# A change to a kernel

A Trainium2 kernel in raw Bass. Each change is traced through the code before it is run; then its result is given, and at the end why.

## The inputs

From the reference program:

~~~python
D_MODEL = 1024
BATCH = 1
SEQ = 512
DEPTH = 1
DEC_BATCH = 1
DEC_SEQ = 32
PAST_LEN = 256
CHUNK = 64
Q_BLOCK = 128
HG_HEADS = 4
HG_KDIM = 128
HG_VDIM = 128
HG_WIDTH = HG_HEADS * HG_KDIM
FOX_HEADS = 8
FOX_HEAD_DIM = 64
FOX_WIDTH = FOX_HEADS * FOX_HEAD_DIM
MIX_WIDTH = HG_WIDTH + FOX_WIDTH
IN_SPLITS = [HG_WIDTH, 2 * HG_WIDTH, 3 * HG_WIDTH, 4 * HG_WIDTH,
             4 * HG_WIDTH + FOX_WIDTH, 4 * HG_WIDTH + 2 * FOX_WIDTH, 4 * HG_WIDTH + 3 * FOX_WIDTH]
IN_COLS = 4 * HG_WIDTH + 3 * FOX_WIDTH + FOX_HEADS
N_EXPERTS = 16
N_GROUPS = 4
EXPERTS_PER_GROUP = N_EXPERTS // N_GROUPS
TOP_K = 2
D_EXPERT = 512
N_MOD = 6
FOX_F_BIAS_INIT = 3.0
EPS = 1e-6
kernel_name = 'hybrid_hgrn2_fox_moe_stream_step'
_drawn_inputs = setup_inputs
def setup_inputs(seed: int = 0) -> dict:
    key = jax.random.key(seed)
    ks = jax.random.split(key, 24)
    f32 = jnp.float32
    def nrm(k, shape, scale=1.0):
        return jax.random.normal(k, shape, f32) * scale
    d_in = D_MODEL ** -0.5
    return {
        'x_prompt': nrm(ks[0], (BATCH, SEQ, D_MODEL)),
        'x_sample': nrm(ks[1], (DEC_BATCH, DEC_SEQ, D_MODEL)),
        'cache_fox_k': nrm(ks[2], (DEPTH, DEC_BATCH, PAST_LEN, FOX_HEADS, FOX_HEAD_DIM)),
        'cache_fox_v': nrm(ks[3], (DEPTH, DEC_BATCH, PAST_LEN, FOX_HEADS, FOX_HEAD_DIM)),
        'cache_fox_logf': jax.nn.log_sigmoid(FOX_F_BIAS_INIT + nrm(ks[4], (DEPTH, DEC_BATCH, PAST_LEN, FOX_HEADS))),
        'state_hgrn': nrm(ks[5], (DEPTH, DEC_BATCH, HG_HEADS, HG_KDIM, HG_VDIM), 0.5),
        'c_prompt': nrm(ks[6], (BATCH, D_MODEL)),
        'c_sample': nrm(ks[7], (DEC_BATCH, D_MODEL)),
        'norm_mix_gain': 1.0 + nrm(ks[8], (DEPTH, D_MODEL), 0.02),
        'norm_ffn_gain': 1.0 + nrm(ks[9], (DEPTH, D_MODEL), 0.02),
        'w_ada': nrm(ks[10], (DEPTH, D_MODEL, N_MOD * D_MODEL), 0.5 * d_in),
        'b_ada': nrm(ks[11], (DEPTH, N_MOD * D_MODEL), 0.02),
        'w_in': nrm(ks[12], (DEPTH, D_MODEL, IN_COLS), d_in),
        'hg_lower_bounds': nrm(ks[13], (DEPTH, HG_WIDTH), 0.1),
        'hg_norm_gain': 1.0 + nrm(ks[14], (DEPTH, HG_WIDTH), 0.02),
        'fox_f_bias': FOX_F_BIAS_INIT + nrm(ks[15], (DEPTH, FOX_HEADS), 0.1),
        'fox_out_gain': 1.0 + nrm(ks[16], (DEPTH, FOX_WIDTH), 0.02),
        'w_out': nrm(ks[17], (DEPTH, MIX_WIDTH, D_MODEL), MIX_WIDTH ** -0.5),
        'w_router': nrm(ks[18], (D_MODEL, N_EXPERTS), d_in),
        'b_router': nrm(ks[19], (N_EXPERTS,), 0.01),
        'w_exp_gate': nrm(ks[20], (DEPTH, N_EXPERTS, D_MODEL, D_EXPERT), d_in),
        'w_exp_up': nrm(ks[21], (DEPTH, N_EXPERTS, D_MODEL, D_EXPERT), d_in),
        'w_exp_down': nrm(ks[22], (DEPTH, N_EXPERTS, D_EXPERT, D_MODEL), D_EXPERT ** -0.5),
        'final_norm_gain': 1.0 + nrm(ks[23], (D_MODEL,), 0.02),
    }
def setup_inputs(seed=0):
    import zlib
    import numpy as np
    out = dict(_drawn_inputs(seed))
    spreads = {}
    factors = {'state_hgrn': 8.0,
     'hg_norm_gain': 28.959,
     'fox_out_gain': 16.862,
     'final_norm_gain': 8.467,
     'norm_ffn_gain': 4.035}
    for name, (base, spread) in spreads.items():
        noise = np.random.default_rng([zlib.crc32(name.encode()), seed]).standard_normal(out[name].shape)
        drawn = base * np.exp(spread * noise) if base else spread * noise
        out[name] = jnp.asarray(drawn.astype(out[name].dtype))
    for name, factor in factors.items():
        out[name] = (out[name] * factor).astype(out[name].dtype)
    return out
~~~

## The kernel

This version passes the check below. Parts that the changes do not touch are left out, as marked.

~~~python
from contextlib import ExitStack
import concourse.bass as bass
from concourse import mybir
F32 = mybir.dt.float32
I32 = mybir.dt.int32
ALU = mybir.AluOpType
ACT = mybir.ActivationFunctionType
AX = mybir.AxisListType
P = 128
D = 1024
KT = D // P
SEQ, NDEC, PAST = 512, 32, 256
TOK = SEQ + NDEC
HALF = TOK // 2
NTILE = 5
ROWS = [P] * 4 + [NDEC]
HGH, HW = 4, 512
FH, FD = 8, 64
NE, NG, EPG = 16, 4, 4
DE = 512
FT = DE // P
ET = 32
CAPT = (TOK + ET - 1) // ET
MAXT = 2 * NE + 2 * TOK // ET
QD = D // 4
# ... lines 26 to 33 left out
def bcast(ap, parts):
    return ap.partition_broadcast(parts)
def build(nc, a, out):
    ctx = ExitStack()
    with ctx:
        def sb(name, shape, dt=F32):
            return ctx.enter_context(nc.sbuf_tensor(name, shape, dt))
        def sem(name):
            return ctx.enter_context(nc.semaphore(name))
        W = sb("weights", [P, 12 * SLOT])
        x = sb("x", [P, NTILE, D])
        hT = sb("hT", [P, KT, TOK])
        R = sb("R", [P, 18560])
        ident = sb("ident", [P, P])
        cpad = sb("cpad", [P, KT, 32])
        st = sb("stats", [P, 160])
        bank = [ctx.enter_context(nc.psum_tensor(f"bank{i}", [P, 512], F32)) for i in range(8)]
        def view(t, off, *shape):
            n = 1
            for s in shape:
                n *= s
            v = t[:, off:off + n]
            if len(shape) == 2:
                v = v.rearrange("p (a b) -> p a b", b=shape[1])
            if len(shape) == 3:
                v = v.rearrange("p (a b c) -> p a b c", b=shape[1], c=shape[2])
            return v
        hflat = hT[:, :, :].rearrange("p k t -> p (k t)")
# ... lines 62 to 82 left out
        S = view(W, WA + 6656, HGH, P)
# ... lines 84 to 123 left out
        mod_d = dram("mod_d", (2, 6 * D))
# ... lines 125 to 129 left out
        def grp(name, b, eng):
            where[name] = len(plan)
            plan.append((name, b, eng))
# ... lines 133 to 159 left out
        for step, after in reversed(list(zip(range(-1, NTILE), (1, 4, 6, 8, 10, 11)))):
# ... lines 161 to 215 left out
                grp(f"r{i - 2}1", 1, "act")
        for i in (3, 4):
            grp(f"r{i}0", 0, "act")
# ... lines 219 to 225 stand in the diff
        count = {"act": 0, "dve": 0}
        for name, b, eng in plan:
            count[eng] += 1
            rank[name] = (eng, count[eng])
            before[name] = last.get(b)
            last[b] = name
        def filled(eng, name):
            eng.wait_ge(pe_done, where[name] + 1)
        def taken(eng, name):
            who, n = rank[name]
            eng.wait_ge(read_out[who], n)
        order = {"act": [], "dve": []}
        def read(eng, name, ins):
            assert rank[name] == (eng, len(order[eng]) + 1), name
            order[eng].append(name)
            ins.then_inc(read_out[eng], 1)
# ... lines 242 to 284 left out
        s_x2 = sem("x2_half_ready")
# ... lines 286 to 296 left out
        s_rd = sem("routing_ready")
# ... lines 298 to 301 left out
        def vlink(dve, ins):
            steps["dve"] += 1
            ins.then_inc(s_dv, 1)
            dve.wait_ge(s_dv, steps["dve"])
        def alink(act, ins):
            steps["act"] += 1
            ins.then_inc(s_ac, 1)
            act.wait_ge(s_ac, steps["act"])
# ... lines 310 to 331 left out
        for r, first in enumerate(("hT00", "hf00", "fk0")):
            for k in range(KT):
                lastuse[f"ada{r}_{k}"] = first if k < (2 if r == 0 else 4) else f"ada{r}"
# ... lines 335 to 355 left out
        s_gu = sem("gate_up_done")
        s_sil = sem("silu_done")
        s_he = sem("hidden_ready")
# ... lines 359 to 364 stand in the diff
        XT = view(R, 768, KT, ET)
        hs = view(R, 1024, P)
        he = view(R, 1152, FT, ET)
        heT = view(R, 1280, FT, ET)
        ysb = view(R, 1408, 2 * QD)
        T0 = 4 * D
        prb = view(R, T0, NTILE, NE)
        sel = view(R, T0 + 80, NTILE, NE)
        msk6 = view(R, 5904, NTILE + 1, NE)
# ... lines 374 to 376 left out
        gts = view(R, T0 + 240, NTILE, NE)
        t80 = [view(R, T0 + 320 + 80 * n, NTILE, NE) for n in range(6)]
        g20 = [view(R, T0 + 800 + 20 * n, NTILE, NG) for n in range(8)]
        brt = view(R, T0 + 960, NE)
        s5 = [view(R, T0 + 992 + 8 * n, NTILE) for n in range(6)]
        gA, gB = view(R, T0 + 912, NTILE), view(R, T0 + 920, NTILE)
        tri = view(R, T0 + 1072, P)
        ones = view(R, T0 + 1200, P)
        tf = [view(R, T0 + 1328 + 16 * n, NE) for n in range(4)]
        cnt_i = view(R, T0 + 1392, NE).bitcast(I32)
        ntile_i = view(R, T0 + 1408, NE).bitcast(I32)
        base_i = view(R, T0 + 1424, NE + 3).bitcast(I32)
# ... lines 389 to 391 left out
        quarter = view(R, T0 + 1443, 1)
        quarter_out = view(R, T0 + 1051, 1)
# ... lines 394 to 396 left out
        dst_r = view(R, T0 + 976, 2 * NTILE)
        dst_t = view(R, T0 + 1056, 2 * NTILE)
        entry = view(R, T0 + 1464, 2 * NTILE, 2)
# ... lines 400 to 417 stand in the diff
        s_out = [sem(f"y_out{i}") for i in range(2)]
        wg = a["w_exp_gate"].rearrange("l e (p k) f -> p (l e) k f", p=P)
        wu = a["w_exp_up"].rearrange("l e (p k) f -> p (l e) k f", p=P)
        wd = a["w_exp_down"].rearrange("l e (p k) f -> p (l e) k f", p=P)
        wmem = [(W, 0), (W, 6 * SLOT), (R, 18560 - 6 * SLOT)]
        def wexp(par):
            t, b = wmem[par]
            return (view(t, b, KT, DE), view(t, b + 2 * SLOT, KT, DE), view(t, b + 4 * SLOT, FT, D))
# ... lines 426 to 428 left out
        def load_piece(sp, par, place, e, piece, two_before):
# ... lines 430 to 432 left out
            src = (wg, wu, wd)[piece // 2][:, bass.ds(e, 1), :, :].rearrange("p o k f -> p (o k) f")
            ks = dst.shape[1] // 2
            ks = slice((piece % 2) * ks, (piece % 2 + 1) * ks)
            sp.dma_start(dst[:, ks, :], src[:, ks, :]).then_inc(s_we[par][place % 2], 16)
        def load_x(sp):
            for i in range(4):
                sp.dma_start(x[:, i, :], a["x_prompt"][0, i * P:(i + 1) * P, :]).then_inc(s_x[i], 16)
            sp.dma_start(x[0:NDEC, 4, :], a["x_sample"][0]).then_inc(s_x[4], 16)
        @block.sync
        def _(sp):
# ... lines 443 to 447 left out
            for name, _, _ in ring:
# ... lines 449 to 459 left out
                elif name.startswith("wo"):
                    k = int(name[2])
                    sp.dma_start(wslot(name, D), w_out[:, 2 * k:2 * k + 2, :]).then_inc(s_w[s], 16)
# ... lines 463 to 465 left out
            def first_pieces(e, places, pieces):
                for place, piece in zip(places, pieces):
                    load_piece(sp, e, place, e, piece, recent.pop(0))
                    recent.append((s_we[e][place % 2], 16 * (place // 2 + 1)))
# ... lines 470 to 476 left out
            sp.wait_ge(s_x2, 2 * NTILE)
            first_pieces(1, (2, 3), (2, 3))
            filled(sp, "lg")
            first_pieces(1, (4, 5), (4, 5))
            both(sp, s_h2w)
# ... lines 482 to 489 stand in the diff
                done = sp.value_load(base_i[0:1, bass.ds(e - 2, 1)], min_val=1, max_val=MAXT)
                for piece in range(6):
                    if piece == 0:
                        sp.wait_ge(s_gu, done)
                        sp.sem_inc(s_released, 1)
                    if piece == 4:
                        sp.wait_ge(s_yd, done + 1)
                        sp.sem_inc(s_released, 1)
# ... lines 498 to 502 left out
            with sp.Fori(1, NE // 3) as three:
                for par in range(3):
                    next_expert(par, three * 3 + par, three)
            next_expert(0, NE - 1, NE // 3)
            pairs = sp.value_load(base_i[0:1, NE + 1:NE + 2], min_val=NE, max_val=MAXT // 2)
            for n in range(2):
                sp.wait_ge(s_yst[n], pairs * 16)
                sp.sem_inc(s_released, 1)
            def load_y(i):
# ... lines 512 to 524 stand in the diff
            sp.wait_ge(s_lout, 32)
            sp.wait_ge(s_sout, 32)
        @block.gpsimd
        def _(pool):
            g = nc.gpsimd
            plink(pool, g.memset(st[:], 0.0))
            plink(pool, g.memset(st[:, 126:127], EPS))
            plink(pool, g.memset(ident[:], 0.0))
            g.affine_select(ident[:], ident[:], [[-1, P]], ALU.not_equal, 1.0, base=0,
# ... lines 534 to 539 left out
            def bias_rows(r):
                for gi in range(2):
                    pool.dma_start(badd[gi:gi + 97:32, :], bada[r]).then_inc(s_badd, 16)
            def mod_rows(r):
                taken(pool, f"ada{r}")
                for gi in range(2):
                    pool.dma_start(mod_d[gi, r * SLOT:(r + 1) * SLOT].rearrange("(j n) -> j n", j=4),
                                   msb[gi:gi + 97:32, :]).then_inc(s_modw, 16)
# ... lines 548 to 550 left out
            pool.dma_start(hgain, bcast(a["hg_norm_gain"][0], P)).then_inc(s_small, 16)
# ... lines 552 to 589 left out
            pool.dma_start(out["fox_logf_sample"][0, 0], lfo[0:NDEC, 4, :]).then_inc(s_lout, 16)
            pool.dma_start(ck_d, cf[0:8, 0:SEQ]).then_inc(s_ckw, 16)
            pool.dma_start(cks_d, cf[0:8, SEQ:SEQ + PAST + NDEC]).then_inc(s_ckw, 16)
# ... lines 593 to 597 left out
            pool.dma_start(ckB.rearrange("p h t -> p (h t)"), bcast(ck_d.rearrange("h t -> (h t)"), P)).then_inc(s_ckr, 16)
# ... lines 599 to 607 left out
            pool.dma_start(ckS[0:NDEC].rearrange("p h t -> p (h t)"),
                           bcast(cks_d.rearrange("h t -> (h t)"), NDEC)).then_inc(s_ckr, 16)
            pool.dma_start(fgain, bcast(a["fox_out_gain"][0], P)).then_inc(s_ckr, 16)
# ... lines 611 to 628 left out
            for gi in range(2):
                n = P if gi == 0 else NDEC
                pool.dma_start(mod1[0:n, gi, :], bcast(mod_d[gi, SLOT:2 * SLOT], n)).then_inc(s_mod1, 16)
                pool.dma_start(mod2[0:n, gi, :], bcast(mod_d[gi, 4 * D:5 * D], n)).then_inc(s_mod1, 16)
            pool.dma_start(ngain, bcast(a["norm_ffn_gain"][0], P)).then_inc(s_mod1, 16)
# ... lines 634 to 638 left out
            pool.dma_start(brt, bcast(a["b_router"], P)).then_inc(s_brt, 16)
# ... lines 640 to 654 left out
            def residual(i):
                n = ROWS[i]
                pool.wait_ge(s_x[i], 32)
                for c in range(2):
                    taken(pool, f"y{i}{c if i < 4 else 0}")
                    xs = x[0:n, i, c * 512:(c + 1) * 512]
                    g.tensor_tensor(xs, xs, gt[c][0:n, :], ALU.add).then_inc(s_x2, 1)
            def shift_h2(i):
                n, gi = ROWS[i], i // 4
                pool.wait_ge(s_h2a, i + 1)
                g.tensor_tensor(h2[i][0:n, :], h2[i][0:n, :], mod1[0:n, gi, D:2 * D], ALU.add).then_inc(s_h2, 1)
# ... lines 666 to 673 left out
            pool.dma_start(h2_d[SEQ:TOK, :], h2[4][0:NDEC, :]).then_inc(s_h2w[0], 16)
            pool.wait_ge(s_rd, 1)
            later_pairs = pool.value_load(base_i[0:1, NE + 2:NE + 3], min_val=NE - 1, max_val=MAXT // 2 - 1)
# ... lines 677 to 680 left out
            def gather(par):
                pool.sem_inc(s_begun, 1)
# ... lines 683 to 685 left out
            def scatter(par):
                pool.sem_inc(s_begun, 1)
                pool.indirect_dma_start(y_quarters, bass.IndirectOffsetOnAxis(ap=scatter_rows[par], axis=0),
                                        ysb[:, par * QD:(par + 1) * QD], None,
                                        bounds_check=last_y, oob_is_err=False).then_inc(s_yst[par], 16)
            for n in range(2):
                g.tensor_copy(gather_rows[n], tseq[:, n, 0:1]).then_inc(s_idx, 1)
                pool.wait_ge(s_idx, n + 1)
                gather(n)
            def next_gather(u, par):
                pool.wait_ge(s_xs, u * 2 + (par + 1))
                g.tensor_copy(gather_rows[par], tseq[:, bass.ds(u * 2 + (par + 2), 1), 0]).then_inc(s_idx, 1)
            def next_scatter(u, par):
                if not isinstance(u, int):
                    pool.wait_ge(s_yst[par], u * 16)
                g.tensor_copy(scatter_rows[par], tseq[:, bass.ds(u * 2 + par, 1), 1]).then_inc(s_idx, 1)
                pool.wait_ge(s_ye, u * 2 + (par + 2))
# ... lines 703 to 713 left out
            with pool.Fori(1, later_pairs) as u:
# ... lines 715 to 721 left out
            for par in range(2):
                next_scatter(later_pairs, par)
                pool.wait_ge(s_idx, later_pairs * 4 + (par + 5))
                scatter(par)
# ... lines 726 to 735 stand in the diff
            filled(act, "cT")
            act.wait_ge(s_cpad, 1)
            A.copy(gainT, bank[0][:, 16:24])
            read("act", "cT", A.activation(cpad[:, :, 0:2].rearrange("p k g -> p g k"),
                                           bank[0][:, 0:16].rearrange("p (g k) -> p g k", g=2), ACT.Silu))
            act.wait_ge(s_ident, 1)
            for i in range(NTILE):
# ... lines 743 to 746 left out
                A.activation(h1[0][0:n, :], x[0:n, i, :], ACT.Square, accum_out=st[0:n, i:i + 1]).then_inc(s_ss, 1)
            for i in range(NTILE):
                n = ROWS[i]
                for c in range(2):
                    filled(act, f"hT{i}{c}")
                    read("act", f"hT{i}{c}", A.copy(hT[:, 4 * c:4 * c + 4, i * P:i * P + n],
# ... lines 753 to 755 left out
            for k in range(4):
                for gi, ts in ((0, slice(0, SEQ)), (1, slice(SEQ, TOK))):
                    ins = A.activation(hT[:, k, ts], hT[:, k, ts], ACT.Identity, bias=modT[:, gi, k:k + 1],
                                       scale=modT[:, gi, KT + k:KT + k + 1])
# ... lines 760 to 774 left out
            for h in range(HGH):
# ... lines 776 to 778 left out
                A.activation(ex, ex, ACT.Ln, bias=1.0).then_inc(s_ln, 1)
                act.wait_ge(s_kx, h + 1)
                A.activation(kk[:, h, :], fr, ACT.Exp).then_inc(s_kk, 1)
# ... lines 782 to 795 left out
            def exp_levels(i):
                n = ROWS[i]
                for lv in levels(n):
                    seen["lv"] += 1
                    act.wait_ge(s_lv, seen["lv"])
                    A.activation(X[i % 2][:, lv, :, 0:n], X[i % 2][:, lv, :, 0:n], ACT.Exp).then_inc(s_le, 1)
            def exp_ends(i):
                n = ROWS[i]
                act.wait_ge(s_ke, i + 1)
                A.activation(E[i % 2][:, :, 0:n], bb[:, :, i * P:i * P + n], ACT.Exp).then_inc(s_le, 1)
                A.activation(kE[i % 2][:, :, 0:n], kE[i % 2][:, :, 0:n], ACT.Exp).then_inc(s_le, 1)
# ... lines 807 to 809 left out
            A.activation(ssel[0:8, 0:TOK], ssel[0:8, 0:TOK], ACT.Ln, bias=1.0).then_inc(s_ln, 1)
# ... lines 811 to 813 left out
            for item in schedule:
# ... lines 815 to 819 left out
                if item[0] == "hgrn":
                    i = item[1]
                    if i >= 0:
# ... lines 823 to 830 left out
                        for h in range(HGH):
                            A.activation(squares[0:n, h, :], bank[4][0:n, h * P:(h + 1) * P],
                                         ACT.Square, accum_out=st[0:n, 10 + 4 * i + h:11 + 4 * i + h]).then_inc(s_sq, 1)
                    if i + 2 < NTILE:
                        exp_ends(i + 2)
            def fox_squares(n_q):
# ... lines 837 to 841 left out
                A.activation(osq[0:n, :], foxo[0:n, q, :], ACT.Square, accum_out=st[0:n, 80 + n_q:81 + n_q]).then_inc(s_fq, 1)
            for kind, n_q, q, c in fox:
# ... lines 844 to 847 left out
                if kind == "s":
# ... lines 849 to 852 left out
                    for h in (2 * c, 2 * c + 1):
                        taken(act, f"s{q}{h}")
                        sums = 60 + 8 * (n_q % 2) + h
                        A.activation(pp[buf + h % 2][0:n, 0:L], pp[buf + h % 2][0:n, 0:L], ACT.Exp, bias=st[0:n, 50 + h:51 + h], scale=-1.0,
                                     accum_out=st[0:n, sums:sums + 1]).then_inc(s_pexp, 1)
                if kind == "t":
                    filled(act, f"t{q}{2 * c}")
                    src = bank[4][:, :].rearrange("p (a b) -> p a b", a=4)
# ... lines 861 to 869 left out
            for i in range(NTILE):
# ... lines 871 to 874 left out
                read("act", f"m{i}0", A.copy(hT[:, 0:4, i * P:i * P + n],
                                             bank[(0, 2)[i % 2]][:, :].rearrange("p (k t) -> p k t", k=4)[:, :, 0:n]))
            def square_x2(i):
                n = ROWS[i]
                act.wait_ge(s_x2, 2 * i + 2)
                A.activation(h2[i][0:n, :], x[0:n, i, :], ACT.Square, accum_out=st[0:n, 90 + i:91 + i]).then_inc(s_x2q, 1)
            def h2_turned(i):
# ... lines 882 to 884 left out
                for c in range(2):
                    filled(act, f"r{i}{c}")
                    read("act", f"r{i}{c}", A.copy(h2T[i % 2][:, 4 * c:4 * c + 4, 0:n],
# ... lines 888 to 891 left out
                h2_turned(i)
                if i + 2 < NTILE:
                    square_x2(i + 2)
# ... lines 895 to 940 stand in the diff
            lb = bank[2][:, 0:NTILE * NE].rearrange("p (n e) -> p n e", e=NE)
            vlink(dve, V.tensor_copy(prb[:, 0:4, :], lb[:, 0:4, :]))
            read("dve", "lg", V.tensor_copy(prb[0:NDEC, 4, :], lb[0:NDEC, 4, :]))
# ... lines 944 to 951 left out
            vlink(dve, V.tensor_tensor(sel, prb, brt.unsqueeze(1).broadcast_to([P, NTILE, NE]), ALU.add))
            def ranks(values, rk):
                n = values.shape[1]
                greater, equal = (c[:, 0:n] for c in cmps)
                other, own = (values.unsqueeze(d).broadcast_to([P, n, EPG, EPG]) for d in (2, 3))
                V.tensor_tensor(greater, other, own, ALU.is_gt)
                vlink(dve, V.tensor_tensor(equal, other, own, ALU.is_equal))
                vlink(dve, V.tensor_tensor(equal, equal, before4.unsqueeze(1).broadcast_to([P, n, EPG, EPG]), ALU.mult))
# ... lines 960 to 981 left out
            pb = bank[3][:, 0:NTILE * NE].rearrange("p (n e) -> p n e", e=NE)
            read("dve", "pos", V.tensor_tensor(t80[2], pb, tf[3].unsqueeze(1).broadcast_to([P, NTILE, NE]), ALU.add))
# ... lines 984 to 992 left out
            V.tensor_copy(quarter, quarter_i)
            vlink(dve, V.tensor_copy(dst_t, tile_i))
            vlink(dve, V.scalar_tensor_tensor(dst_r, dst_t, -float(ET), dst, ALU.mult, ALU.add))
            V.tensor_scalar(quarter_out, quarter, float(32 * TOK), None, ALU.add)
            V.tensor_tensor(row_hot, iota_r.unsqueeze(1).broadcast_to([P, 2 * NTILE, P]),
                            dst_r.unsqueeze(2).broadcast_to([P, 2 * NTILE, P]), ALU.is_equal)
            vlink(dve, V.tensor_tensor(tile_hot, iota_t.unsqueeze(1).broadcast_to([P, 2 * NTILE, MAXT + 2]),
                                       dst_t.unsqueeze(2).broadcast_to([P, 2 * NTILE, MAXT + 2]), ALU.is_equal))
            V.tensor_tensor(tile_entry, tile_hot.unsqueeze(3).broadcast_to([P, 2 * NTILE, MAXT + 2, 2]),
                            entry.unsqueeze(2).broadcast_to([P, 2 * NTILE, MAXT + 2, 2]), ALU.mult).then_inc(s_oh, 1)
            V.tensor_copy(ntile_i[0:1, :], tf[1][0:1, :])
            V.memset(base_i[0:1, 0:1], 0)
            vlink(dve, V.tensor_copy(base_i[0:1, 1:NE + 1], tf[2][0:1, :]))
# ... lines 1006 to 1017 stand in the diff
            vlink(dve, V.memset(s5[3][64:128, 4:5], 1.0))
            vlink(dve, V.reciprocal(s5[3], s5[3]))
            vlink(dve, V.tensor_tensor(gts, gts, wide(s5[3]), ALU.mult))
            vlink(dve, V.tensor_tensor(t80[3], t80[2], wide(s5[4]), ALU.is_equal))
            vlink(dve, V.tensor_tensor(t80[3], t80[3], gts, ALU.mult))
# ... lines 1023 to 1028 stand in the diff
            def rstd(y, ss, width):
                n, w = y.shape[0], y.shape[1]
                v, t = st[0:n, 110:110 + w], st[0:n, 118:118 + w]
# ... lines 1032 to 1048 left out
            for n, half in enumerate(LEVELS[2:]):
# ... lines 1050 to 1055 left out
            for i in range(NTILE):
# ... lines 1057 to 1059 left out
                V.tensor_scalar(h1[i % 2][0:n, :], x[0:n, i, :], st[0:n, 5 + i:6 + i], None, ALU.mult).then_inc(s_h1, 1)
# ... lines 1061 to 1082 left out
            for h in range(HGH):
# ... lines 1084 to 1092 left out
                for i in range(NTILE):
                    cs = slice(i * P, i * P + ROWS[i])
# ... lines 1095 to 1118 left out
            def end_exponents(i):
                n = ROWS[i]
                bt = bb[:, :, i * P:i * P + n]
                V.tensor_tensor(kE[i % 2][:, :, 0:n], bt[:, :, n - 1:n].broadcast_to([P, HGH, n]), bt, ALU.subtract).then_inc(s_ke, 1)
# ... lines 1123 to 1160 left out
            def attention(i):
# ... lines 1162 to 1169 left out
                for c, nm in enumerate(("Da", "Db")):
                    filled(dve, f"{nm}{i}")
                    src = bank[1 + c][0:n, 0:384].rearrange("p (h l t) -> p h l t", h=2, l=6)
# ... lines 1173 to 1234 left out
            for kind, n_q, q, c in fox:
# ... lines 1236 to 1250 left out
                if kind == "t":
                    filled(dve, f"t{q}{2 * c + 1}")
                    src = bank[5][:, :].rearrange("p (a b) -> p a b", a=4)
# ... lines 1254 to 1266 left out
            for i in range(NTILE):
                n, c = ROWS[i], 85 + QT.index(i)
                V.scalar_tensor_tensor(foxo[0:n, i, :], foxo[0:n, i, :], st[0:n, c:c + 1], fgain[0:n, :], ALU.mult, ALU.mult).then_inc(s_fo, 1)
# ... lines 1270 to 1280 left out
            def scale_h2(i):
                n, gi = ROWS[i], i // 4
# ... lines 1283 to 1286 left out
            for i in range(4):
                for c in range(2):
                    filled(dve, f"y{i}{c}")
                    if i:
                        dve.wait_ge(s_x2, 2 * (i - 1) + c + 1)
# ... lines 1292 to 1296 left out
            dve.wait_ge(s_x2, 8)
# ... lines 1298 to 1303 left out
            for c in range(2):
                xs = x[0:NDEC, 4, c * 512:(c + 1) * 512]
                V.tensor_tensor(xs, xs, gt[c][0:NDEC, :], ALU.add).then_inc(s_x2, 1)
# ... lines 1307 to 1309 left out
            V.tensor_tensor(h2[4][0:NDEC, :], h2[4][0:NDEC, :], mod1[0:NDEC, 1, D:2 * D], ALU.add).then_inc(s_h2s, 1)
            route(dve, V)
            dve.wait_ge(s_rd, 1)
            dve.sem_inc(s_he, 1)
            total = dve.value_load(base_i[0:1, NE:NE + 1], min_val=2 * NE, max_val=MAXT)
            def reorder_rows(t, place):
# ... lines 1316 to 1318 left out
                V.tensor_copy(xsort, xg[:, bass.ds(place * QD, QD)].rearrange("p (r b) -> p b r", b=KT)).then_inc(s_xs, 1)
                dve.wait_ge(s_xs, t + 1)
            def turn_rows(t):
                V.transpose(XT.rearrange("p b r -> p (b r)"), xsort.rearrange("p b r -> p (b r)")).then_inc(s_xt, 1)
                dve.wait_ge(s_xt, t + 1)
# ... lines 1324 to 1362 stand in the diff
            taken(pe, f"t{q}{2 * c}")
            taken(pe, f"t{q}{2 * c + 1}")
            widths = [P] * (q + 1) if q < 4 else [P, P, NDEC]
            for j, w in enumerate(widths):
                for h in (2 * c, 2 * c + 1):
                    hc = slice(h * FD, (h + 1) * FD)
                    if q < 4:
                        v = v_fox[:, j, hc]
                    else:
                        v = vc[:, j, hc] if j < 2 else v_fox[0:NDEC, 4, hc]
                    ins = T.matmul(bank[6][FD * (h % 2):FD * (h % 2) + FD, c * P:c * P + n], v, pT[buf + h % 2][0:w, j, 0:n],
# ... lines 1374 to 1376 left out
        def _(pe):
            T = nc.tensor
            issued = []
            def begin(name):
                if before[name]:
                    taken(pe, before[name])
            def end(name, ins):
                assert where[name] == len(issued), (name, len(issued), plan[len(issued)])
                issued.append(name)
                ins.then_inc(pe_done, 1)
# ... lines 1387 to 1473 left out
            def attention(i):
# ... lines 1475 to 1486 left out
                for c, nm in enumerate(("Da", "Db")):
                    begin(f"{nm}{i}")
                    pe.wait_ge(s_xm, level_operands(i + 1, 0))
                    src = bank[1 + c][:, 0:384].rearrange("p (h l t) -> p h l t", h=2, l=6)
                    for hh in range(2):
                        h = 2 * c + hh
                        for lv in range(2, 8):
                            for j in range(n // 32):
                                b = slice(32 * j, 32 * j + 32)
                                tb = slice(t0 + 32 * j, t0 + 32 * j + 32)
# ... lines 1497 to 1545 left out
            for kind, n_q, q, c in fox:
# ... lines 1547 to 1571 left out
                if kind == "t":
                    for h in pair:
                        begin(f"t{q}{h}")
                        pe.wait_ge(s_pexp, 8 * n_q + h + 1)
                        tb = chunk(bank[4 + h % 2])
# ... lines 1577 to 1617 left out
            for i in range(4):
                for c in range(2):
                    b = bank[4 + (2 * i + c) % 4]
                    begin(f"y{i}{c}")
                    for k in range(KT):
                        ins = T.matmul(b[:, :], hT[:, k, i * P:(i + 1) * P], wslot(f"wo{k // 2}", D)[:, k % 2, c * 512:(c + 1) * 512],
                                       start=(k == 0), stop=(k == KT - 1))
                    end(f"y{i}{c}", ins)
# ... lines 1626 to 1629 left out
            begin("y40")
            for k in range(KT):
                for j in range(4):
                    ins = T.matmul(bank[4][32 * j:32 * j + 32, 0:256], hT[:, k, SEQ:], wslot(f"wo{k // 2}", D)[:, k % 2, j * 256:(j + 1) * 256],
                                   start=(k == 0), stop=(k == KT - 1))
            end("y40", ins)
# ... lines 1636 to 1639 left out
            begin("pos")
            pe.wait_ge(s_mk, 1)
            pe.wait_ge(s_rc, 1)
            flat = msk6.rearrange("p n e -> p (n e)")
            ends = (NTILE + 1) * NE
            T.matmul(bank[3][:, 0:ends], tri, flat, start=True, stop=False)
# ... lines 1646 to 1657 stand in the diff
            def gate_up(par, t):
                W2 = wpair(par)
                pe.wait_ge(s_xt, t + 1)
                pe.wait_ge(s_he, t + 1)
                for k in range(KT):
                    for j in range(4):
                        ins = T.matmul(bank[2][32 * j:32 * j + 32, 0:2 * P].rearrange("p (w f) -> p w f", w=2), XT[:, k, :],
                                       W2[:, :, k, j * P:(j + 1) * P], start=(k == 0), stop=(k == KT - 1))
                ins.then_inc(s_gu, 1)
            def down(par, n):
                Wd = wexp(par)[2]
                pe.wait_ge(s_ht, n)
                pe.wait_ge(s_ye, n)
                for f in range(FT):
                    for j in range(4):
                        ins = T.matmul(bank[6][32 * j:32 * j + 32, 0:QD], heT[:, f, :], Wd[:, f, j * QD:(j + 1) * QD],
                                       start=(f == 0), stop=(f == FT - 1))
                ins.then_inc(s_yd, 1)
            def expert(par, e, loads_done, first=False):
                for c in range(2):
                    pe.wait_ge(s_we[par][c], loads_done)
                nt = pe.value_load(ntile_i[0:1, bass.ds(e, 1)], min_val=2, max_val=CAPT)
                base = pe.value_load(base_i[0:1, bass.ds(e, 1)], min_val=0, max_val=MAXT)
                gate_up(par, base)
                if not first:
                    down((par + 2) % 3, base)
                with pe.Fori(1, nt) as i:
                    gate_up(par, base + i)
                    down(par, base + i)
            for par in range(3):
                expert(par, par, 48, first=(par == 0))
            with pe.Fori(1, NE // 3) as three:
                for par in range(3):
                    expert(par, three * 3 + par, three * 48 + 48)
# ... lines 1692 to 1697 stand in the diff
_OUTS = [('y_prompt', (1, 512, 1024)), ('y_sample', (1, 32, 1024)), ('hgrn_state_prompt', (1, 1, 4, 128, 128)),
         ('fox_k_prompt', (1, 1, 512, 8, 64)), ('fox_v_prompt', (1, 1, 512, 8, 64)), ('fox_logf_prompt', (1, 1, 512, 8)),
         ('hgrn_state_sample', (1, 1, 4, 128, 128)), ('fox_k_sample', (1, 1, 32, 8, 64)), ('fox_v_sample', (1, 1, 32, 8, 64)),
# ... lines 1701 to 1719 left out
~~~

## The check

Each version is built for the chip and then run in the instruction-level simulator with its race detector on. The run must end, and the outputs must be finite and agree with the reference within bounds. A version can fail by a data race, a semaphore race, a deadlock, NaN or inf, wrong values, a read of memory that it has not written, or a refusal by the build. The simulator fills memory that was never written with NaN and refuses most reads of bytes that still belong to an earlier tile.

## Change 1, to the kernel above

~~~diff
--- before.py
+++ after.py
@@ -219,7 +219,8 @@
             grp(f"r{i}1", 1, "act")
         grp("lg", 2, "dve")
         grp("pos", 3, "dve")
-        grp("tab", 5, "dve")
+        grp("tab", 6, "dve")
+        grp("gates", 6, "dve")
         pe_done = sem("pe_done")
         read_out = {"act": sem("act_read_out"), "dve": sem("dve_read_out")}
         rank, before, last = {}, {}, {}
@@ -359,6 +360,7 @@
         s_ht = sem("hiddenT_ready")
         s_yd = sem("down_done")
         s_ye = sem("y_evicted")
+        s_fac = sem("gate_factor_step")
         s_yst = [sem(f"y_stored{n}") for n in range(2)]
         xg = view(R, 0, 2 * QD)
         xsort = view(R, 512, KT, ET)
@@ -400,18 +402,23 @@
         iota_r = view(R, T0 + 1484, P)
         iota_t = view(R, T0 + 1484 + P, MAXT + 2)
         tseq = view(R, T0 + 1072, MAXT + 2, 2).bitcast(I32)
-        row_hot = view(R, 640, 2 * NTILE, P)
-        tile_hot = view(R, 1920, 2 * NTILE, MAXT + 2)
-        tile_entry = view(R, 2600, 2 * NTILE, MAXT + 2, 2)
+        row_hot = view(R, 1920, 2 * NTILE, P)
+        tile_hot = view(R, 3200, 2 * NTILE, MAXT + 2)
+        tile_entry = view(R, 0, 2 * NTILE, MAXT + 2, 2)
         ya = [view(W, 6 * SLOT + n * D, D) for n in range(NTILE)]
         yb = [view(W, 6 * SLOT + (NTILE + n) * D, D) for n in range(NTILE)]
-        gateF = view(hflat, 0, 2, D)
+        gateF = view(hflat, 0, 2, QD)
+        factor = view(hflat, 2 * QD, QD)
         fing = view(hflat, 2 * D, D)
         jk = view(hflat, 3 * D, D)
+        psums = {1: (0, 1), 2: (3, 5), 3: (4, 7)}
+        FIN = [0, 4, 1, 2, 3]
+        row_gate = view(R, 3880, 2, MAXT + 3)
         s_ya = [sem(f"y_rows_in{i}") for i in range(NTILE)]
         s_ph3 = sem("final_in")
-        s_ga = sem("higher_output_gated")
-        s_gated = sem("combined_and_gated")
+        s_tg = sem("tile_gates_ready")
+        s_rg = sem("row_gates_ready")
+        s_part = sem("outputs_added")
         s_comb = sem("residual_added")
         s_fsq = sem("final_square")
         s_fin = sem("final_ready")
@@ -482,8 +489,8 @@
             sp.wait_ge(s_gath[0], 16)
             first_pieces(2, range(3, 6), (0, 1, 2))
             for gi in range(2):
-                n = P if gi == 0 else NDEC
-                sp.dma_start(gateF[0:n, gi, :], bcast(mod_d[gi, 5 * D:6 * D], n)).then_inc(s_ph3, 16)
+                for j in range(4):
+                    sp.dma_start(gateF[32 * j:32 * j + 32, gi, :], bcast(mod_d[gi, 5 * D + j * QD:5 * D + (j + 1) * QD], 32)).then_inc(s_ph3, 16)
             sp.dma_start(fing, bcast(a["final_norm_gain"], P)).then_inc(s_ph3, 16)
             sp.wait_ge(s_rd, 1)
             def next_expert(par, e, uses):
@@ -512,13 +519,13 @@
                 n = ROWS[i]
                 sp.dma_start(ya[i][0:n, :], y_d[i * P:i * P + n, :]).then_inc(s_ya[i], 16)
                 sp.dma_start(yb[i][0:n, :], y_d[TOK + i * P:TOK + i * P + n, :]).then_inc(s_ya[i], 16)
-            for i in range(NTILE):
+            for i in FIN:
                 load_y(i)
-            for i in range(NTILE):
-                n = ROWS[i]
-                sp.wait_ge(s_fin, i + 1)
+            for m, i in enumerate(FIN):
+                n = ROWS[i]
+                sp.wait_ge(s_fin, m + 1)
                 sp.dma_start(out["y_prompt"][0, i * P:i * P + n, :] if i < 4 else out["y_sample"][0],
-                             ya[i][0:n, :]).then_inc(s_out[i % 2], 16)
+                             ya[i][0:n, :]).then_inc(s_out[m % 2], 16)
             both(sp, s_out)
             both(sp, s_kout)
             sp.wait_ge(s_vout, 16 * NTILE)
@@ -726,10 +733,6 @@
             for n in range(2):
                 pool.wait_ge(s_gath[n], later_pairs * 16 + 32)
                 pool.wait_ge(s_yst[n], later_pairs * 16 + 16)
-            for i in range(NTILE):
-                n = ROWS[i]
-                pool.wait_ge(s_gated, i + 1)
-                g.tensor_tensor(x[0:n, i, :], x[0:n, i, :], ya[i][0:n, :], ALU.add).then_inc(s_comb, 1)
         @block.scalar
         def _(act):
             A = nc.scalar
@@ -895,46 +898,21 @@
             act.wait_ge(s_lx, 1)
             A.activation(prb, prb, ACT.Exp).then_inc(s_lex, 1)
             act.wait_ge(s_rd, 1)
-            act.sem_inc(s_ye, 1)
             total = act.value_load(base_i[0:1, NE:NE + 1], min_val=2 * NE, max_val=MAXT)
-            later_pairs = act.value_load(base_i[0:1, NE + 2:NE + 3], min_val=NE - 1, max_val=MAXT // 2 - 1)
-            def silu(t):
+            with act.Fori(0, total) as t:
                 act.wait_ge(s_gu, t + 1)
                 A.activation(hs, bank[2][:, 0:P], ACT.Silu).then_inc(s_sil, 1)
-            def y_out(n, place):
-                act.wait_ge(s_yd, n + 1)
-                A.copy(ysb[:, bass.ds(place * QD, QD)], bank[6][:, 0:QD]).then_inc(s_ye, 1)
-            silu(0)
-            for t in range(1, 5):
-                silu(t)
-                if t > 2:
-                    act.wait_ge(s_yst[(t + 1) % 2], 16)
-                y_out(t, (t + 1) % 2)
-            with act.Fori(5, total) as t:
-                silu(t)
-                act.wait_ge(s_yst[0], (t - 1) // 2 * 16)
-                act.wait_ge(s_yst[1], (t - 2) // 2 * 16)
-                y_out(t, (t + 1) % 2)
-            for n in range(2):
-                act.wait_ge(s_yst[n], later_pairs * 16)
-            y_out(total, (total + 1) % 2)
-            act.wait_ge(s_ye, total + 1)
-            act.sem_inc(s_ye, 1)
-            def gate_a(i):
-                n = ROWS[i]
-                act.wait_ge(s_ya[i], 32)
-                A.activation(ya[i][0:n, :], ya[i][0:n, :], ACT.Copy, scale=gA[0:n, i:i + 1]).then_inc(s_ga, 1)
-            gate_a(0)
-            gate_a(1)
-            gate_a(2)
-            for i in range(NTILE):
-                n = ROWS[i]
-                if i + 3 < NTILE:
-                    gate_a(i + 3)
-                act.wait_ge(s_comb, i + 1)
-                if i:
-                    act.wait_ge(s_fsq, i)
-                A.activation(jk[0:n, :], x[0:n, i, :], ACT.Square, accum_out=st[0:n, 100 + i:101 + i]).then_inc(s_fsq, 1)
+            for m, i in enumerate(FIN):
+                n = ROWS[i]
+                if m:
+                    act.wait_ge(s_fsq, m)
+                if i in psums:
+                    act.wait_ge(s_part, i)
+                    alink(act, A.activation(jk[0:n, 0:512], bank[psums[i][0]][0:n, :], ACT.Square, accum_out=st[0:n, 100 + m:101 + m]))
+                    A.activation(jk[0:n, 512:D], bank[psums[i][1]][0:n, :], ACT.Square, accum_out=st[0:n, 130 + m:131 + m]).then_inc(s_fsq, 1)
+                else:
+                    act.wait_ge(s_comb, m + 1)
+                    A.activation(jk[0:n, :], x[0:n, i, :], ACT.Square, accum_out=st[0:n, 100 + m:101 + m]).then_inc(s_fsq, 1)
         def route(dve, V):
             vlink(dve, V.memset(prb, 0.0))
             filled(dve, "lg")
@@ -1006,12 +984,6 @@
             vlink(dve, V.tensor_scalar(base_i[0:1, NE + 1:NE + 2], tf[2][0:1, NE - 1:NE], 1.0, None, ALU.add))
             vlink(dve, V.tensor_scalar(base_i[0:1, NE + 1:NE + 2], base_i[0:1, NE + 1:NE + 2], 1, None, ALU.arith_shift_right))
             vlink(dve, V.tensor_scalar(base_i[0:1, NE + 2:NE + 3], base_i[0:1, NE + 1:NE + 2], -1.0, None, ALU.add))
-            filled(dve, "tab")
-            tb = bank[5][:, 0:2 * (MAXT + 2)].rearrange("p (t c) -> p t c", c=2)
-            V.tensor_scalar(tseq[:, :, 0], tb[:, :, 0], 4.0, quarter, ALU.mult, ALU.add)
-            read("dve", "tab", V.tensor_scalar(tseq[:, :, 1], tb[:, :, 1], 4.0, quarter_out, ALU.mult, ALU.add))
-            taken(dve, "tab")
-            dve.sem_inc(s_rd, 1)
             vlink(dve, V.tensor_tensor(gts, prb, msk, ALU.mult))
             vlink(dve, V.tensor_reduce(s5[3], gts, AX.X, ALU.add))
             V.memset(s5[3][32:64, 4:5], 1.0)
@@ -1023,6 +995,16 @@
             V.tensor_reduce(gA, t80[3], AX.X, ALU.add)
             vlink(dve, V.tensor_tensor(t80[4], gts, t80[3], ALU.subtract))
             vlink(dve, V.tensor_reduce(gB, t80[4], AX.X, ALU.add))
+            filled(dve, "tab")
+            tb = bank[6][:, 0:2 * (MAXT + 2)].rearrange("p (t c) -> p t c", c=2)
+            V.tensor_scalar(tseq[:, :, 0], tb[:, :, 0], 4.0, quarter, ALU.mult, ALU.add)
+            read("dve", "tab", V.tensor_scalar(tseq[:, :, 1], tb[:, :, 1], 4.0, quarter_out, ALU.mult, ALU.add))
+            taken(dve, "tab")
+            dve.sem_inc(s_rd, 1)
+            for c, weight in ((0, gA), (1, gB)):
+                ins = V.tensor_tensor(tile_hot[:, c * NTILE:(c + 1) * NTILE, :], tile_hot[:, c * NTILE:(c + 1) * NTILE, :],
+                                      weight.unsqueeze(2).broadcast_to([P, NTILE, MAXT + 2]), ALU.mult)
+            ins.then_inc(s_tg, 1)
         @block.vector
         def _(dve):
             V = nc.vector
@@ -1324,39 +1306,88 @@
             reorder_rows(0, 0)
             turn_rows(0)
             reorder_rows(1, 1)
-            with dve.Fori(0, total) as t:
+            dve.sem_inc(s_ye, 1)
+            dve.sem_inc(s_fac, 3)
+            later_pairs = dve.value_load(base_i[0:1, NE + 2:NE + 3], min_val=NE - 1, max_val=MAXT // 2 - 1)
+            def hidden(t):
                 dve.wait_ge(s_gu, t + 1)
                 turn_rows(t + 1)
                 dve.wait_ge(s_sil, t + 1)
                 V.tensor_tensor(he.rearrange("p b r -> p r b"), hs.rearrange("p (r b) -> p r b", b=FT),
                                 bank[2][:, P:2 * P].rearrange("p (r b) -> p r b", b=FT), ALU.mult).then_inc(s_he, 1)
                 reorder_rows(t + 2, t % 2)
+            def turn_hidden(t):
                 dve.wait_ge(s_he, t + 2)
                 dve.wait_ge(s_yd, t + 1)
                 V.transpose(heT.rearrange("p b r -> p (b r)"), he.rearrange("p b r -> p (b r)")).then_inc(s_ht, 1)
                 dve.wait_ge(s_ht, t + 1)
-            dve.wait_ge(s_ph3, 48)
-            def combine(i):
-                n, gi = ROWS[i], i // 4
-                A_, B_ = ya[i][0:n, :], yb[i][0:n, :]
-                dve.wait_ge(s_ga, i + 1)
-                vlink(dve, V.scalar_tensor_tensor(A_, B_, gB[0:n, i:i + 1], A_, ALU.mult, ALU.add))
-                V.tensor_tensor(A_, A_, gateF[0:n, gi, :], ALU.mult).then_inc(s_gated, 1)
+            def gate_factors(t):
+                V.tensor_copy(st[:, 140:142], row_gate[:, :, bass.ds(t, 1)].rearrange("p g o -> p (g o)")).then_inc(s_fac, 1)
+                dve.wait_ge(s_fac, t * 3 + 1)
+                V.tensor_scalar(factor, gateF[:, 1, :], st[:, 141:142], None, ALU.mult).then_inc(s_fac, 1)
+                dve.wait_ge(s_fac, t * 3 + 2)
+                V.scalar_tensor_tensor(factor, gateF[:, 0, :], st[:, 140:141], factor, ALU.mult, ALU.add).then_inc(s_fac, 1)
+                dve.wait_ge(s_fac, t * 3 + 3)
+            def y_out(n, place):
+                V.tensor_tensor(ysb[:, bass.ds(place * QD, QD)], bank[6][:, 0:QD], factor, ALU.mult).then_inc(s_ye, 1)
+            hidden(0)
+            filled(dve, "gates")
+            read("dve", "gates", V.tensor_copy(row_gate[:, :, 1:], bank[6][:, 0:2 * (MAXT + 2)].rearrange("p (g t) -> p g t", g=2)))
+            taken(dve, "gates")
+            turn_hidden(0)
+            dve.wait_ge(s_ph3, 144)
+            for t in range(1, 5):
+                hidden(t)
+                gate_factors(t)
+                turn_hidden(t)
+                if t > 2:
+                    dve.wait_ge(s_yst[(t - 1) % 2], 16)
+                y_out(t - 1, (t - 1) % 2)
+            with dve.Fori(5, total) as t:
+                hidden(t)
+                gate_factors(t)
+                turn_hidden(t)
+                dve.wait_ge(s_yst[0], (t - 1) // 2 * 16)
+                dve.wait_ge(s_yst[1], (t - 2) // 2 * 16)
+                y_out(t - 1, (t - 1) % 2)
+            gate_factors(total)
+            for n in range(2):
+                dve.wait_ge(s_yst[n], later_pairs * 16)
+            dve.wait_ge(s_yd, total + 1)
+            y_out(total - 1, (total + 1) % 2)
+            dve.wait_ge(s_ye, total + 1)
+            dve.sem_inc(s_ye, 1)
+            def add_outputs(i):
+                n = ROWS[i]
+                dve.wait_ge(s_ya[i], 32)
+                vlink(dve, V.tensor_tensor(x[0:n, i, :], x[0:n, i, :], ya[i][0:n, :], ALU.add))
+                V.tensor_tensor(x[0:n, i, :], x[0:n, i, :], yb[i][0:n, :], ALU.add).then_inc(s_comb, 1)
             def roots(first, stop):
                 dve.wait_ge(s_fsq, stop)
+                vlink(dve, V.tensor_tensor(st[:, 100 + first:100 + stop], st[:, 100 + first:100 + stop],
+                                           st[:, 130 + first:130 + stop], ALU.add))
                 rstd(st[:, 105 + first:105 + stop], st[:, 100 + first:100 + stop], D)
-            def normalise(i):
-                n = ROWS[i]
-                V.scalar_tensor_tensor(ya[i][0:n, :], x[0:n, i, :], st[0:n, 105 + i:106 + i], fing[0:n, :],
-                                       ALU.mult, ALU.mult).then_inc(s_fin, 1)
-            for i in range(NTILE):
-                combine(i)
-            roots(0, 3)
+            def normalise(m):
+                i = FIN[m]
+                n = ROWS[i]
+                if i in psums:
+                    for c in range(2):
+                        cs = slice(c * 512, c * 512 + 512)
+                        ins = V.scalar_tensor_tensor(ya[i][0:n, cs], bank[psums[i][c]][0:n, :], st[0:n, 105 + m:106 + m], fing[0:n, cs],
+                                                     ALU.mult, ALU.mult)
+                else:
+                    ins = V.scalar_tensor_tensor(ya[i][0:n, :], x[0:n, i, :], st[0:n, 105 + m:106 + m], fing[0:n, :],
+                                                 ALU.mult, ALU.mult)
+                ins.then_inc(s_fin, 1)
+            add_outputs(0)
+            add_outputs(4)
+            roots(0, 2)
             normalise(0)
             normalise(1)
+            roots(2, 4)
             normalise(2)
-            roots(3, NTILE)
             normalise(3)
+            roots(4, 5)
             normalise(4)
         def fox_values(pe, T, n_q, q, c):
             n, buf = ROWS[q], 2 * (c % 2)
@@ -1646,12 +1677,24 @@
             for j in range(1, NTILE + 1):
                 ins = T.matmul(bank[3][:, j * NE:ends], ones, flat[:, 0:ends - j * NE], start=False, stop=(j == NTILE))
             end("pos", ins)
+            pe.wait_ge(s_x2, 2 * NTILE)
+            for i, places in psums.items():
+                for c, b in enumerate(places):
+                    taken(pe, last[b])
+                    ins = T.matmul(bank[b][:, :], ident[:, :], x[:, i, c * 512:(c + 1) * 512], start=True, stop=False)
             begin("tab")
             pe.wait_ge(s_oh, 1)
             for j in range(2 * NTILE):
-                ins = T.matmul(bank[5][:, 0:2 * (MAXT + 2)], row_hot[:, j, :], tile_entry[:, j, :, :].rearrange("p t c -> p (t c)"),
+                ins = T.matmul(bank[6][:, 0:2 * (MAXT + 2)], row_hot[:, j, :], tile_entry[:, j, :, :].rearrange("p t c -> p (t c)"),
                                start=(j == 0), stop=(j == 2 * NTILE - 1))
             end("tab", ins)
+            begin("gates")
+            pe.wait_ge(s_tg, 1)
+            for gi, blocks in enumerate(((0, 1, 2, 3, 5, 6, 7, 8), (4, 9))):
+                for j in blocks:
+                    ins = T.matmul(bank[6][:, gi * (MAXT + 2):(gi + 1) * (MAXT + 2)], row_hot[:, j, :], tile_hot[:, j, :],
+                                   start=(j == blocks[0]), stop=(j == blocks[-1]))
+            end("gates", ins)
             pe.wait_ge(s_rd, 1)
             taken(pe, "tab")
             pe.sem_inc(s_yd, 1)
@@ -1692,6 +1735,12 @@
             expert(0, NE - 1, (NE // 3 + 1) * 48)
             total = pe.value_load(base_i[0:1, NE:NE + 1], min_val=2 * NE, max_val=MAXT)
             down(0, total)
+            for i, places in psums.items():
+                pe.wait_ge(s_ya[i], 32)
+                for c, b in enumerate(places):
+                    for src in (ya, yb):
+                        ins = T.matmul(bank[b][:, :], ident[:, :], src[i][:, c * 512:(c + 1) * 512], start=False, stop=(src is yb))
+                ins.then_inc(s_part, 1)
 _INS = ['x_prompt', 'x_sample', 'cache_fox_k', 'cache_fox_v', 'cache_fox_logf', 'state_hgrn', 'c_prompt', 'c_sample',
         'norm_mix_gain', 'norm_ffn_gain', 'w_ada', 'b_ada', 'w_in', 'hg_lower_bounds', 'hg_norm_gain', 'fox_f_bias',
         'fox_out_gain', 'w_out', 'w_router', 'b_router', 'w_exp_gate', 'w_exp_up', 'w_exp_down', 'final_norm_gain']
~~~

### Trace

1. Hunks in order.
 - Plan: `tab` moves from bank 5 to bank 6; `gates` joins it.
 - New semaphores `s_fac`, `s_tg`, `s_rg`, `s_part`.
 - In R, `row_hot`, `tile_hot`, `tile_entry` move and `row_gate` is new. In hT, `gateF` shrinks and `factor` is new.
 - Sync: eight `gateF` loads, output order `FIN`.
 - GpSimd loses the residual adds.
 - ScalarE loses y eviction and gating and squares from PSUM.
 - `route` computes gates before `s_rd` and weights `tile_hot`.
 - VectorE takes over eviction with `factor`.
 - TensorE preloads x into banks 0, 1, 3, 5, 4, 7, forms `gates`, and adds y at the end.

2. R layout. MAXT = 32 + 34 = 66, so MAXT+2 = 68. `row_hot` is 1920..3200, `tile_hot` 3200..3880, `row_gate` 3880 + 2*69 = 4018, below T0 = 4096. `tile_entry` is 0..1360, over `xg`, `xsort`, `XT`, `hs`, `he` and most of `heT`. Can a gather land in it while TensorE reads it? Pool waits `s_rd`, which VectorE raises after `filled(dve, "tab")`, so the `tab` matmuls have finished. `ysb` ends at 1920, so `row_hot` survives until `gates`. Earlier tenants of 0..640 are in omitted lines.

3. `tile_hot` in place. `tile_entry` was computed from it earlier on VectorE, and `s_oh` and `filled "tab"` lie between. TensorE's `tab` reads only `row_hot` and `tile_entry`. gA is followed by the linked t80[4] operation and gB is itself linked, so both have landed. `s_tg` sits on the second multiply, and VectorE is strict FIFO. Blocks 0-4 take gA and 5-9 take gB, the same ya/yb pairing as `gA`/ya and `gB`/yb before. Idle rows of tile 4 have divisor 1; their mask rows are in omitted lines.

4. `gates` in bank 6. `begin` takes `tab`. The second group has start=True and clears the bits of the whole bank, but the first group (columns 0..67) is already complete and only bits are cleared, as the Trainium skill's PSUM page states. Columns 68..135 hold the sample gates. VectorE copies them into `row_gate[:, :, 1:]` after `filled`, and `taken` waits for that. TensorE's first `down` needs `s_ht` 1, raised by `turn_hidden(0)` after this read. Column 0 stays unwritten; is it read? `gate_factors(t)` starts at t=1, so no. Read order on VectorE is lg, pos, tab, gates, matching the plan.

5. `gate_factors` counts: preset 3; t=1 gives 4, 5, 6 against waits 4, 5, 6; t=5 waits 16, 17, 18; the last has t=total after t=total-1. The factor for t holds column t, i.e. tile t-1, and `y_out(t-1)` uses it. Partition 32j+r gets `gateF` quarter j, matching bank 6's rows. `s_ph3` is 9*16 = 144. `factor` at 512..768 follows `gateF` 0..512 and is before `fing`. `"p g o -> p (g o)"` merges a trailing size-1 axis; the Trainium skill does not say how the builder treats it, though the printed code merges a size-1 axis in the weight loads.

6. `s_ye` and `s_yd`. `s_ye` preset 1; y_out of tile k makes k+2. `down(n)` waits `s_ye` n, so down 2 needs tile 0 evicted. `turn_hidden(t)` waits `s_yd` t+1, meaning down number t has finished, and `y_out(t-1)` reads after that. The `s_yst` waits: at t=5 place 0 needs 32, given by (5-1)//2*16; at t=6 place 1 needs 32, given by (6-2)//2*16. At the end both need L*16, which covers either parity of total. The extra `sem_inc` covers an odd total.

7. Does eviction inside VectorE's stream close a cycle with Pool? `y_out(k)` now follows `hidden(k+1)`, whose `reorder_rows(k+3)` needs gather k+3. Before, it needed only gather k+2. Pool's `next_scatter` for tile k waits `s_ye` k+2. If Pool waited there before issuing gather k+3, all would stop. The loop body is in omitted lines 703-721.

8. Evidence on that order: the tail waits `s_idx` at 4L+5+par; gathers number L+2 per place (`later_pairs * 16 + 32`) and scatters before the tail 2L, so 2(L+2)+2L = 4L+4 copies precede it. Both last gathers, of tiles 2L+2 and 2L+3, thus come before scatter 2L. The separate tail after `Fori(1, later_pairs)` fits a schedule g(k+4), s(k), leaving exactly two scatters. That would be safe; a strict pairing g(k+2), s(k) would hang. The printed lines lean to the former but leave this as the main doubt.

9. x preload. TensorE waits `s_x2` 10, the total from both incrementers, so no partial mix meets it. `taken(pe, last[b])` guards every bank; bank 3 waits for `pos`, read before `s_oh`. The waits precede `tab`, but VectorE reaches `s_oh` without `tab`. Each group starts in its own bank with start=True, and no other matmul touches banks 0, 1, 3, 4, 5, 7 until the final start=False adds. Operands are fp32, 512 columns, one bank. Tiles 1-3 have full 128 rows.

10. Final adds: after `s_ya[i]` 32, `s_part` becomes 1, 2, 3 in dict order, matching i. ScalarE squares two banks into columns 100+m and 130+m; the first is linked, the second raises `s_fsq`. For m=0, 1 columns 130 and 131 are zero from `memset(st[:], 0.0)`, unless omitted code uses them. `s_comb` reaches 1, 2 for tiles 0, 4, as awaited. `roots(2, 4)` waits `s_fsq` 4. `normalise` overwrites `ya[i]` only after the chain s_part, s_fsq, so TensorE has read it. ScalarE and VectorE touch banks of different tiles, or the same after `s_fsq`, so no collision.

11. Operands: `y_out` and `normalise` each take one PSUM tensor with one SBUF tensor, legal for VectorE. `s_out[m % 2]` totals 48 and 32, as before. The hs buffer: silu t+1 needs `s_gu` t+2, which needs `s_he` t+2, so the read of hs is over. The removed Pool waits on `s_gated` go with their increments; `s_rg` is unused.

12. Weighing: no fault is shown by the printed lines. The riskiest new access is VectorE's read of bank 6 in `y_out(t-1)`, closed by `dve.wait_ge(s_yd, t + 1)` in `turn_hidden`; the riskiest unseen matter is Pool's gather order, where a hang would arise. The forecast is a pass, with a deadlock as the alternative.

Verdict before the run: it passes the check (chance of passing: 75 in 100).

### Result

The version passed the check. It also gave the right result on a Trainium2 chip.

## Why change 1 passed

A near version failed with a data race:

~~~text
RaceCondition: Single-core race (core 0)
READ(hT) without proper synchronization with prior op WRITE(hT) that updates final_in to 80, but this READ only waited on final_in >= 0. The prior op is SDMA packets on HWDGE queue of SP (qSPDynamicHW) engines 0,1,2,3,4,5,6,7,8,9,10,11,12,13,14,15 (#70 on engine 0).
Prior Instruction I-177 :  SP DMACopy out=[dt.float32@hT_set+256:[[4352, 32], [1, 256]]] in=[dt.float32@mod_d_set+11264:[[0, 32], [1, 256]]] queue=qSPDynamicHW mode=Copy oob_is_err=True cce_op=AluOpType.bypass single_packet=False ant_dge_precooked=True  update:S[final_in]+=16
[cut]
~~~

From that version to this one (the hunks that bear on the fault; 3 others are left out):

~~~diff
--- before.py
+++ after.py
@@ -1321,21 +1322,22 @@
                 V.transpose(heT.rearrange("p b r -> p (b r)"), he.rearrange("p b r -> p (b r)")).then_inc(s_ht, 1)
                 dve.wait_ge(s_ht, t + 1)
-            def gate_factors(n):
-                V.tensor_copy(st[:, 140:142], row_gate[:, :, bass.ds(n, 1)].rearrange("p g o -> p (g o)")).then_inc(s_fac, 1)
-                dve.wait_ge(s_fac, n * 3 + 1)
+            def gate_factors(t):
+                V.tensor_copy(st[:, 140:142], row_gate[:, :, bass.ds(t, 1)].rearrange("p g o -> p (g o)")).then_inc(s_fac, 1)
+                dve.wait_ge(s_fac, t * 3 + 1)
                 V.tensor_scalar(factor, gateF[:, 1, :], st[:, 141:142], None, ALU.mult).then_inc(s_fac, 1)
-                dve.wait_ge(s_fac, n * 3 + 2)
+                dve.wait_ge(s_fac, t * 3 + 2)
                 V.scalar_tensor_tensor(factor, gateF[:, 0, :], st[:, 140:141], factor, ALU.mult, ALU.add).then_inc(s_fac, 1)
-                dve.wait_ge(s_fac, n * 3 + 3)
+                dve.wait_ge(s_fac, t * 3 + 3)
             def y_out(n, place):
                 V.tensor_tensor(ysb[:, bass.ds(place * QD, QD)], bank[6][:, 0:QD], factor, ALU.mult).then_inc(s_ye, 1)
             hidden(0)
             filled(dve, "gates")
-            read("dve", "gates", V.tensor_copy(row_gate, bank[6][:, 0:2 * (MAXT + 2)].rearrange("p (g t) -> p g t", g=2)))
+            read("dve", "gates", V.tensor_copy(row_gate[:, :, 1:], bank[6][:, 0:2 * (MAXT + 2)].rearrange("p (g t) -> p g t", g=2)))
             taken(dve, "gates")
             turn_hidden(0)
+            dve.wait_ge(s_ph3, 144)
             for t in range(1, 5):
                 hidden(t)
-                gate_factors(t - 1)
+                gate_factors(t)
                 turn_hidden(t)
                 if t > 2:
@@ -1380,5 +1382,4 @@
             add_outputs(0)
             add_outputs(4)
-            dve.wait_ge(s_ph3, 144)
             roots(0, 2)
             normalise(0)
~~~

The easiest place to break is the first use of `gateF`. The parent kernel read it only in the final `combine`, behind `dve.wait_ge(s_ph3, 48)`. This change reads it in `gate_factors`, inside the expert loop, while the sync queue fills it by DMA. The rule, from the DMA skill page, is that landed data is known only by the full completion count: eight `gateF` loads and one `fing` load, 9 × 16 = 144. The line `dve.wait_ge(s_ph3, 144)` stands after `turn_hidden(0)`, before the first `gate_factors(1)`.

The near version had the same wait after `add_outputs(4)`, ahead of `roots(0, 2)`, so it covered only the use of `fing`. Its message fits this. I-177 writes `hT` at offset 256 over 32 partitions from `mod_d` offset 11264 = 6144 + 5120, which is the `gi` 1, `j` 0 load, the fifth, raising `final_in` to 5 × 16 = 80. The reader had waited for 0. The message does not print the reader; it is likely `V.tensor_scalar(factor, gateF[:, 1, :], ...)`, the first `gateF` read. The other printed edits shift the `row_gate` columns and the `s_fac` counts; the message does not involve them.

The trace in hindsight. The forecast was right. Step 5 comes nearest to the deciding point: it counts `s_ph3` as 9*16 = 144, but never says that this wait stands before the first read at t=1, and step 12 names bank 6 as the riskiest access instead. Recounted: the `s_fac` waits 4, 5, 6 at t=1, the 4L+4 index copies before the tail, and the `s_out` totals 48 and 32 all hold. Steps 7 and 8 rested on left-out Pool lines; the clean run settles that gather k+3 is not stuck behind scatter k. It also settles the size-1 axis merge in step 5. Step 2 left the earlier tenants of R, and step 10 the possible other use of columns 130 and 131, to omitted lines; no fault showed there.

To carry over. When a change moves the first read of a DMA-loaded buffer earlier, into a loop, check that the wait for the full completion count of all its loads moved ahead of that read, not just that the count is right.
